# A change to a kernel

A Trainium2 kernel in Tile. Each change is traced through the code before it is run; then its result is given, and at the end why.

## The inputs

From the reference program:

~~~python
D_MODEL = 2048
BATCH = 1
SEQ = 512
DEPTH = 1
CHUNK = 64
MIX_WIDTH = D_MODEL
POOL_WIDTH = MIX_WIDTH // 2
POOL_WINDOWS = (2, 4, 8, 16)
POOL_GROUP = POOL_WIDTH // len(POOL_WINDOWS)
HGRN_WIDTH = MIX_WIDTH - POOL_WIDTH
HGRN_HEAD_DIM = 128
HGRN_HEADS = HGRN_WIDTH // HGRN_HEAD_DIM
IN_WIDTH = POOL_WIDTH + 4 * HGRN_WIDTH
D_FF = 4 * D_MODEL
EPS = 1e-6
kernel_name = "hybrid_pool_hgrn2_sandwich_block"
_drawn_inputs = setup_inputs
def setup_inputs(seed: int = 0) -> dict:
    key = jax.random.key(seed)
    ks = jax.random.split(key, 16)
    f32 = jnp.float32
    nrm = lambda k, s, sc: jax.random.normal(k, s, f32) * sc
    gain = lambda k, s: 1.0 + 0.05 * jax.random.normal(k, s, f32)
    return {
        "x": jax.random.normal(ks[0], (BATCH, SEQ, D_MODEL), f32),
        "w_in": nrm(ks[1], (DEPTH, D_MODEL, IN_WIDTH), D_MODEL ** -0.5),
        "pool_w": nrm(ks[2], (DEPTH, len(POOL_WINDOWS), POOL_GROUP, POOL_GROUP), POOL_GROUP ** -0.5),
        "pool_b": nrm(ks[3], (DEPTH, len(POOL_WINDOWS), POOL_GROUP), 0.02),
        "pool_scale": gain(ks[4], (DEPTH, POOL_WIDTH)),
        "lb_logits": nrm(ks[5], (DEPTH + 1, HGRN_WIDTH), 0.5),
        "hgrn_norm_w": gain(ks[6], (DEPTH, HGRN_WIDTH)),
        "w_out": nrm(ks[7], (DEPTH, MIX_WIDTH, D_MODEL), MIX_WIDTH ** -0.5),
        "norm_mix_pre": gain(ks[8], (DEPTH, D_MODEL)),
        "norm_mix_post": gain(ks[9], (DEPTH, D_MODEL)),
        "norm_mlp_pre": gain(ks[10], (DEPTH, D_MODEL)),
        "norm_mlp_post": gain(ks[11], (DEPTH, D_MODEL)),
        "w_mlp_in": nrm(ks[12], (DEPTH, D_MODEL, D_FF), D_MODEL ** -0.5),
        "w_mlp_out": nrm(ks[13], (DEPTH, D_FF, D_MODEL), D_FF ** -0.5),
    }
def setup_inputs(seed=0):
    import zlib
    import numpy as np
    out = dict(_drawn_inputs(seed))
    spreads = {}
    factors = {'pool_b': 5.34}
    for name, (base, spread) in spreads.items():
        noise = np.random.default_rng([zlib.crc32(name.encode()), seed]).standard_normal(out[name].shape)
        drawn = base * np.exp(spread * noise) if base else spread * noise
        out[name] = __import__('jax').numpy.asarray(drawn.astype(out[name].dtype))
    for name, factor in factors.items():
        out[name] = (out[name] * factor).astype(out[name].dtype)
    return out
~~~

## The kernel

This version passes the check below. Parts that the changes do not touch are left out, as marked.

~~~python
from contextlib import ExitStack
import concourse.bass as bass
import concourse.tile as tile
from concourse import mybir
from concourse.masks import make_identity
from concourse._compat import with_exitstack
F32 = mybir.dt.float32
F32R = mybir.dt.float32r
U32 = mybir.dt.uint32
AF = mybir.ActivationFunctionType
ALU = mybir.AluOpType
AX = mybir.AxisListType
PSUM = bass.MemoryType.PSUM
P = 128
T = 512
NT = T // P
D = 2048
DFF = 8192
HW = 1024
EPS = 1e-6
PAD = 16
LEVELS = (1, 2, 4, 8, 16, 32, 64)
# ... lines 23 to 43 left out
):
# ... lines 45 to 48 left out
    const = ctx.enter_context(tc.tile_pool(name="const", bufs=1))
    small = ctx.enter_context(tc.tile_pool(name="small", bufs=2))
    pairs = ctx.enter_context(tc.tile_pool(name="pairs", bufs=6))
    wraw = ctx.enter_context(tc.tile_pool(name="wraw", bufs=2))
    wspl = ctx.enter_context(tc.tile_pool(name="wspl", bufs=2))
    dram = ctx.enter_context(tc.tile_pool(name="dram", bufs=1, space=bass.MemoryType.DRAM))
    psg_pool = tc.tile_pool(name="psg", bufs=4, space=PSUM)
    psg = psg_pool.__enter__()
    pss_pool = tc.tile_pool(name="pss", bufs=4, space=PSUM)
    pss = pss_pool.__enter__()
    hg = tc.tile_pool(name="hg", bufs=1)
    hgp = hg.__enter__()
    late = {}
    def junk_tile(shape, name, kind=F32):
        if "tp2" in late:
            return late["tp2"].tile(shape, kind, tag="junk", bufs=1, name=name)
        return hgp.tile(shape, kind, tag="junk", bufs=2, name=name)
    x2_dram = dram.tile([T, D], F32, name="x2_dram")
    h1_dram = dram.tile([DFF // 512, 2, P, 4, 256], F32, name="h1_dram")
    mix_dram = dram.tile([2, 2, 2, P, 4, 256], F32, name="mix_dram")
    sum_dram = {(n2, i, e): dram.tile([P, 4, 512], F32, name=f"ws{n2}{i}{e}")
                for n2 in range(2) for e in range(2) for i in (5, 6, 4, 7)}
    ident = const.tile([P, P], F32, name="ident")
    make_identity(nc, ident)
    ones = const.tile([P, P], F32, name="ones")
    nc.gpsimd.memset(ones, 1.0)
    ones_r = hgp.tile([P, P], F32R, name="ones_r")
    nc.vector.tensor_copy(ones_r, ones)
    masks = {}
    for m in LEVELS[:-2]:
        nb = 64 // m
        mk = hgp.tile([P, nb, m], F32, tag="mask_all", name=f"mask{m}")
        nc.gpsimd.memset(mk, 1.0)
        nc.gpsimd.affine_select(out=mk, in_=mk, compare_op=ALU.is_ge, fill=0.0,
                                base=0, pattern=[[-2 * m, nb], [0, m]], channel_multiplier=1)
        nc.gpsimd.affine_select(out=mk, in_=mk, compare_op=ALU.is_ge, fill=0.0,
                                base=m - 1, pattern=[[2 * m, nb], [0, m]], channel_multiplier=-1)
        masks[m] = hgp.tile([P, 16 // m, m], F32, name=f"qmask{m}")
        for r in range(0, P, 32):
            nc.gpsimd.tensor_copy(masks[m][r:r + 32], mk[r:r + 32, r // (2 * m):(r + 32) // (2 * m)])
    near_id = hgp.tile([P, 32], F32, name="near_id")
    for r in range(0, P, 32):
        nc.gpsimd.tensor_copy(near_id[r:r + 32], ident[r:r + 32, r:r + 32])
    edge = {}
    for w in (2, 4, 8, 16):
        e = hgp.tile([P, w], F32, name=f"edge{w}")
        for c in range(w):
            nc.gpsimd.memset(e[:, c:c + 1], float(w) / float(c + 1))
        edge[w] = e
    voff = {"npre": 0, "mpre": 16, "hnw": 32, "pscale": 40, "lb0": 48, "lb1": 56, "pb": 64}
    vec = const.tile([P, 72], F32, name="vec")
    nc.sync.dma_start(vec, vecs)
    neg_hnw = const.tile([P, 8], F32, name="neg_hnw")
    nc.gpsimd.tensor_scalar(out=neg_hnw, in0=vec[:, 32:40], scalar1=-1.0, scalar2=None, op0=ALU.mult)
    eps_t = const.tile([P, 1], F32, name="eps_t")
    nc.vector.memset(eps_t, 4.0 * EPS)
    warm = const.tile([P, 1], F32, name="warm")
    nc.scalar.activation(out=warm, in_=ones[:, 0:1], func=AF.Sqrt)
    def vcol(nm, i):
        return vec[:, voff[nm] + i:voff[nm] + i + 1]
    def vcols(nm, n):
        return vec[:, voff[nm]:voff[nm] + n]
    def rsqrt_tiny(dst, m_ap, n):
        s = small.tile([P, n], F32, name="rs_s")
        nc.scalar.activation(out=s, in_=m_ap, func=AF.Sqrt)
        nc.vector.reciprocal(out=dst, in_=s)
        t = small.tile([P, n], F32, name="rs_t")
        nc.vector.tensor_tensor(out=t, in0=dst, in1=dst, op=ALU.mult)
        nc.vector.tensor_tensor(out=t, in0=t, in1=m_ap, op=ALU.mult)
        nc.vector.tensor_scalar(out=t, in0=t, scalar1=-0.5, scalar2=1.5, op0=ALU.mult, op1=ALU.add)
        nc.vector.tensor_tensor(out=dst, in0=dst, in1=t, op=ALU.mult)
    def mean_eps(dst, ss, n):
        nc.vector.tensor_scalar(out=dst, in0=ss, scalar1=1.0 / n, scalar2=EPS, op0=ALU.mult, op1=ALU.add)
    def row_bcast(dst, col):
# ... lines 123 to 126 left out
        else:
            parts, left = [small.tile([P, NT], F32R, name=f"rb_c{k}") for k in range(2)], ones_r
# ... lines 129 to 135 left out
        ps = pss.tile([P, T], F32, tag="s", name="rb_ps")
        for k, dg in enumerate(dgs):
            nc.tensor.matmul(ps, left, dg.rearrange("p a b -> p (a b)"), start=k == 0, stop=k == len(dgs) - 1)
        nc.scalar.copy(out=dst, in_=ps)
    class Clock:
        def __init__(self):
            self.tasks = []
        def add(self, gen, wait=0):
            self.tasks.append([wait, gen])
        def tick(self):
            for tk in list(self.tasks):
                if tk[0] > 0:
                    tk[0] -= 1
                if tk[0] == 0:
                    try:
                        tk[0] = next(tk[1])
                    except StopIteration:
                        self.tasks.remove(tk)
        def drain(self):
            while self.tasks:
                self.tick()
# ... lines 157 to 161 left out
    def w_dma(pieces=1):
        g = w_dma_gen(pieces)
        if pieces > 1:
            return g
        next(g, None)
    def w_dma_gen(pieces):
        i = wnext["dma"]
        if i >= len(wlist):
            if behind["dma"]:
                behind["dma"].pop(0)()
            return
        wnext["dma"] += 1
        ap, br, bc = wlist[i]
        raw = wraw.tile([P, 4, 512], F32, tag="raw", name=f"wr{i}")
        src = ap[br, bc]
        wtiles[i] = raw
        n = 4 // pieces
        for k in range(0, 4, n):
            nc.sync.dma_start(raw[:, k:k + n, :], src[:, k:k + n, :])
            yield
    def plain_block(n2, a, b, e):
        return w_out[2 + e if a == 1 else e, 2 * n2 + b - 1]
    def flat_block(t):
        return t.rearrange("p a b -> p (a b)")
    def sum_steps(n2):
        for i, src, plus in ((5, (1, 1), (1, 2)), (6, 5, (2, 2)), (4, 6, (2, 1)), (7, (2, 2), (1, 2))):
            for e in range(2):
                s_ = sum_dram[n2, src, e] if type(src) is int else plain_block(n2, *src, e)
                yield nc.sync.dma_start(flat_block(sum_dram[n2, i, e]), flat_block(s_), max_dma_last_dim=2048)
            for e in range(2):
                yield nc.gpsimd.dma_start(flat_block(sum_dram[n2, i, e]), flat_block(plain_block(n2, *plus, e)),
                                          accum_op=ALU.add, max_dma_last_dim=2048)
    def all_sums():
        for n2 in range(2):
            yield from sum_steps(n2)
    weight_sums = all_sums()
    def w_split_gen(pieces):
        i = wnext["split"]
        if i >= len(wlist):
            if behind["split"]:
                yield from behind["split"].pop(0)()
            return
        wnext["split"] += 1
        raw = wtiles[i]
        hi = wspl.tile([P, 4, 512], F32R, tag="hi", name=f"wh{i}")
        lo = wspl.tile([P, 4, 512], F32R, tag="lo", name=f"wl{i}")
# ... lines 208 to 216 left out
    def w_split(pieces=2):
        for _ in w_split_gen(pieces):
            pass
    def new_pair(nm):
        t = pairs.tile([P, 2, 4, 512], F32R, tag="pp", name=nm)
        return t[:, 0], t[:, 1]
    unit_no = [0]
    def take_unit():
        i = unit_no[0]
        unit_no[0] += 1
        while wnext["split"] <= i:
            w_split()
            w_dma()
        return wtiles.pop(i)
    def first_block(banks, act, w, kt):
        (ah, al), (wh, wl) = act, w
        for oi, (l, r) in enumerate(((wh, ah), (wh, al), (wl, ah))):
            for j in range(4):
                nc.tensor.matmul(banks[j], l[:, kt, j * P:(j + 1) * P], r[:, kt, :], start=oi == 0, stop=False)
# ... lines 236 to 248 left out
    def new_banks(name):
        return [psg.tile([P, 512], F32, tag="g", name=f"{name}_{j}") for j in range(4)]
# ... lines 251 to 339 left out
    NC = DFF // 512
    xT = [new_pair(f"xT{u}") for u in range(4)]
    ss_x = const.tile([P, NT, 2], F32, name="ss_x")
    rstd1 = const.tile([P, NT], F32, name="rstd1")
    rbc = const.tile([P, T], F32, name="rbc")
    xts = []
    for u in range(4):
        xt = hgp.tile([P, NT, 512], F32, tag=("Q", "K", "V", "ST")[u], name=f"xt{u}")
# ... lines 348 to 357 left out
    for k in range(2):
        xr = pairs.tile([P, 2, D], F32, tag="pp", name=f"xrow{k}")
        for t in range(2):
            x_rows.append(xr[:, t])
    def load_rows(*ts):
        for t in ts:
            nc.sync.dma_start(x_rows[t], x2d[t * P:(t + 1) * P, :])
    def keep_warm(n):
        ps = pss.tile([P, P], F32, tag="s", name="warm_ps")
        for _ in range(n):
            nc.tensor.matmul(ps, ident, ones, start=True, stop=True)
    keep_warm(10)
    def feed_x(u, kt):
        ph, pl = xT[u]
        src = xts[u][:, kt, :]
        gain = vcol("npre", u * 4 + kt)
        if (u, kt) == (0, 0):
            nc.vector.tensor_scalar(out=ph[:, kt, :], in0=src, scalar1=gain, scalar2=None, op0=ALU.mult)
        else:
            nc.scalar.activation(out=ph[:, kt, :], in_=src, func=AF.Copy, scale=gain)
        nc.vector.scalar_tensor_tensor(out=pl[:, kt, :], in0=src, scalar=gain, in1=ph[:, kt, :].bitcast(F32),
                                       op0=ALU.mult, op1=ALU.subtract)
    def norm1():
        for t in range(4):
            for h in range(2):
                half = x_rows[t][:, h * 1024:(h + 1) * 1024]
                nc.scalar.activation(out=half, in_=half, func=AF.Square, accum_out=ss_x[:, t, h:h + 1])
        ssr = small.tile([P, NT], F32, name="ssr")
        nc.vector.tensor_reduce(out=ssr, in_=ss_x, axis=AX.X, op=ALU.add)
        mean_eps(ssr, ssr, D)
        rsqrt_tiny(rstd1, ssr, NT)
        return row_bcast(rbc, rstd1)
    lbv = hgp.tile([P, 8], F32, name="lbv")
    nomlb = hgp.tile([P, 8], F32, name="nomlb")
    omlb = hgp.tile([P, 8], F32, name="omlb")
    def lower_bound_task():
        mx = small.tile([P, 8], F32, name="lb_mx")
        e0 = small.tile([P, 8], F32, name="lb_e0")
        e1 = small.tile([P, 8], F32, name="lb_e1")
# ... lines 397 to 407 left out
    MX = {}
    def mixed_room(nm):
        MX[nm] = pairs.tile([P, 2, 8, 256], F32R, tag="pp", name=f"mx{nm}")
    def mixed(i, e):
        nm, h = {(1, 0): ("12a", 0), (2, 0): ("12a", 1), (4, 0): ("4", 0), (4, 1): ("4", 1),
                 (1, 1): ("12b", 0), (2, 1): ("12b", 1)}[i, e]
        return MX[nm][:, :, 4 * h:4 * h + 4]
    def stash(c, q, k, src, scales, room=None):
        sg = (junk_tile([P, 512], "signed") if room is None else room).rearrange("p (t s) -> p t s", t=2)
        for t in range(2):
            nc.scalar.activation(out=sg[:, t], in_=src[:, t * 256:(t + 1) * 256], func=AF.Copy,
                                 scale=scales[(t + 1 + q) % 2])
        nc.scalar.dma_start(mix_dram[c, q].rearrange("t p k s -> p t k s")[:, :, k, :], sg)
    def pool_chunk(c, tags):
        st = {}
        UW = PAD + T
        def evac(j, bank):
            if j == 0:
                st["U"] = hgp.tile([P, 4, UW], F32, tag=tags[0], name=f"pu{c}")
                nc.gpsimd.memset(st["U"][:, :, 0:PAD], 0.0)
                st["pw"] = hgp.tile([P, 2, 2, 256], F32, tag="ST", name=f"pw{c}")
                nc.sync.dma_start(st["pw"], pool_w[0, 2 * c:2 * c + 2].rearrange("g (ct p) o -> p g ct o", p=P))
            if c:
                nc.vector.tensor_tensor(out=st["U"][:, j, PAD:], in0=bank, in1=rbc, op=ALU.mult)
            else:
                nc.scalar.copy(out=st["U"][:, j, PAD:], in_=bank)
        def task():
            U = st["U"]
# ... lines 436 to 439 left out
            A = hgp.tile([P, 4, UW], F32, tag=tags[1], name=f"pa{c}")
            B = hgp.tile([P, 4, UW], F32, tag=tags[2], name=f"pb{c}")
            def add(dst, src, sh, lo, sl):
                nc.vector.tensor_tensor(out=dst[:, sl, lo:], in0=src[:, sl, lo:], in1=src[:, sl, lo - sh:UW - sh],
                                        op=ALU.add)
            def diff(g, w, s):
                sl = slice(2 * g, 2 * g + 2)
                nc.vector.tensor_tensor(out=s[:, sl, PAD:PAD + w], in0=s[:, sl, PAD:PAD + w],
                                        in1=edge[w].unsqueeze(1).to_broadcast([P, 2, w]), op=ALU.mult)
                nc.vector.scalar_tensor_tensor(out=s[:, sl, PAD:], in0=s[:, sl, PAD:], scalar=1.0 / w,
                                               in1=U[:, sl, PAD:], op0=ALU.mult, op1=ALU.subtract)
            lo2, hi2 = slice(0, 2), slice(2, 4)
            pw = hgp.tile([P, 2, 2, 2, 256], F32R, tag="K", name=f"ps{c}")
# ... lines 453 to 457 left out
            def split(g, sl, s):
                nc.scalar.copy(out=dh, in_=s[:, sl, PAD:])
                nc.vector.tensor_tensor(out=dl, in0=s[:, sl, PAD:], in1=dh.bitcast(F32), op=ALU.subtract)
            def maps(g):
                for o in range(2):
                    ps = pss.tile([P, 512], F32, tag="s", name="pps")
                    for ct in range(2):
                        wh, wl = (pw[:, k, g, ct, o * P:(o + 1) * P] for k in range(2))
                        nc.tensor.matmul(ps, wh, dh[:, ct], start=ct == 0, stop=False)
                        nc.tensor.matmul(ps, wh, dl[:, ct], start=False, stop=False)
                        nc.tensor.matmul(ps, wl, dh[:, ct], start=False, stop=ct == 1)
                    j = 2 * g + o
                    y = U[:, j, PAD:]
                    nc.vector.tensor_scalar(out=y, in0=ps, scalar1=vcol("pb", 4 * c + j),
                                            scalar2=vcol("pscale", 4 * c + j), op0=ALU.add, op1=ALU.mult)
                    if c == 0:
# ... lines 474 to 508 left out
    class Hgrn:
        def __init__(self, c):
            self.c = c
        def evac_f(self, j, bank):
            if j == 0:
                self.F = hgp.tile([P, 4, T], F32, tag="F", name=f"F{self.c}")
            nc.vector.tensor_tensor(out=self.F[:, j, :], in0=bank, in1=rbc, op=ALU.mult)
        def gates(self):
            self.K = hgp.tile([P, 4, T], F32, tag="K", name=f"K{self.c}")
# ... lines 518 to 528 left out
        def evac_q(self, j, bank):
            if j == 0:
                self.Q = hgp.tile([P, 4, T], F32, tag="Q", name=f"Q{self.c}")
            nc.vector.tensor_tensor(out=self.Q[:, j, :], in0=bank, in1=rbc, op=ALU.mult)
            if j == 0:
                clock.add(chain(self.scores, self.states), 2)
        def evac_v(self, t, bank):
            if t == 0:
                self.V = hgp.tile([P, NT, 512], F32, tag="V", name=f"V{self.c}")
            nc.scalar.activation(out=self.V[:, t, :], in_=bank, func=AF.Copy, scale=rstd1[:, t:t + 1])
        def evac_g(self, t, bank):
            if t == 0:
                self.G = hgp.tile([P, NT, 512], F32, tag="K", name=f"G{self.c}")
            nc.scalar.activation(out=self.G[:, t, :], in_=bank, func=AF.Sigmoid, scale=rstd1[:, t:t + 1])
        def scores(self):
            F, Q, K = self.F, self.Q, self.K
            self.ST = hgp.tile([P, 4, NT, P], F32, tag="ST", name=f"ST{self.c}")
            self.near = hgp.tile([P, 4, NT, 32], F32, tag="near", name=f"near{self.c}")
            pr = hgp.tile([P, 4, T], F32, tag="V", name=f"pr{self.c}")
            def near_sums(pr, n):
                ps = pss.tile([P, 4, NT, n], F32, tag="s", name="cps")
                for h in range(4):
                    src = pr[:, h].rearrange("p (w r x) -> p r w x", w=NT, r=4)
                    for r in range(4):
                        rs = slice(32 * r, 32 * r + 32)
                        nc.tensor.matmul(ps[rs, h], ones[:, 0:32], src[:, r], start=True, stop=True)
                return ps.rearrange("p h w x -> p (h w) x")
            for hp in range(2):
                hs = slice(2 * hp, 2 * hp + 2)
# ... lines 558 to 567 left out
            self.merge_near(1, next1.unsqueeze(3))
            nc.gpsimd.memset(self.ST, 0.0)
            self.decay(1, slice(0, 4))
            yield 2
# ... lines 572 to 576 left out
        def level(self, m):
            Q, K = self.Q, self.K
# ... lines 579 to 582 left out
            for h in range(4):
                if h % nh == 0:
                    tiles.append(pss.tile([P, nh, NT, nb, i], F32, tag="s", name="lps"))
# ... lines 586 to 596 left out
            if m <= 16:
                self.merge_near(m, tiles[0].rearrange("p h w b i -> p (h w) b i"))
                return
            for k, ps in enumerate(tiles):
                dst = self.ST[:, nh * k:nh * k + nh].rearrange("p h w t -> p (h w) t")
                src = ps.rearrange("p h w b i -> p (h w) (b i)")
                for r in range(0, P, 2 * m):
                    rs = slice(r, r + m)
                    nc.scalar.copy(out=dst[rs, :, r + m:r + 2 * m], in_=src[rs])
        def merge_near(self, m, src):
            dst = self.near.rearrange("p h w (b two i) -> p (h w) b two i", two=2, i=m)
            nc.vector.copy_predicated(dst[:, :, :, 1, :],
                                      masks[m].bitcast(U32).unsqueeze(1).to_broadcast([P, 16, 16 // m, m]), src)
        def place_near(self):
            for r in range(0, P, 32):
                rs = slice(r, r + 32)
                nc.gpsimd.tensor_copy(self.ST[rs, :, :, rs].rearrange("p h w t -> p (h w) t"),
                                      self.near[rs].rearrange("p h w t -> p (h w) t"))
        def decay(self, m, hs):
            NB = (hs.stop - hs.start) * T // (2 * m)
            Qv, Kv, Fv = (x[:, hs].rearrange("p h (b two i) -> p (h b) two i", two=2, i=m)
                          for x in (self.Q, self.K, self.F))
            nc.vector.tensor_tensor(out=Qv[:, :, 1, :], in0=Qv[:, :, 1, :],
                                    in1=Fv[:, :, 0, m - 1:m].to_broadcast([P, NB, m]), op=ALU.mult)
            nc.vector.tensor_tensor(out=Kv[:, :, 0, :], in0=Kv[:, :, 0, :],
                                    in1=Fv[:, :, 1, m - 1:m].to_broadcast([P, NB, m]), op=ALU.mult)
            nc.vector.tensor_tensor(out=Fv[:, :, 1, m - 1:m], in0=Fv[:, :, 1, m - 1:m],
                                    in1=Fv[:, :, 0, m - 1:m], op=ALU.mult)
        def states(self):
            self.S = []
            kts = {}
            for h in range(5):
                if h < 4:
                    tp = pss.tile([P, NT, P], F32, tag="s", name="ktps")
                    for w in range(3):
                        nc.tensor.transpose(out=tp[:, w, :], in_=self.K[:, h, w * P:(w + 1) * P], identity=ident)
                    kts[h] = hgp.tile([P, 3, P], F32, tag="KT", bufs=2, name="kt")
                    nc.scalar.copy(out=kts[h], in_=tp[:, 0:3, :])
                if h:
                    g = h - 1
                    kv = pss.tile([P, NT, P], F32, tag="s", name="kvps")
# ... lines 638 to 640 left out
                    S = hgp.tile([P, 3, P], F32, tag=f"S{g}", name=f"S{self.c}_{g}")
# ... lines 642 to 648 left out
        def outputs(self):
            c = self.c
            ssh = small.tile([P, 4, NT], F32, name="ssh")
            for h in range(4):
                hs = slice(h * P, (h + 1) * P)
                po = pss.tile([P, NT, P], F32, tag="s", name="po")
# ... lines 655 to 665 left out
            rh = small.tile([P, 4, NT], F32, name="rh")
# ... lines 667 to 674 left out
            for h in range(4):
                ps = pss.tile([P, 512], F32, tag="s", name="ops")
                for w in range(NT):
                    nc.tensor.transpose(out=ps[:, w * P:(w + 1) * P], in_=self.G[:, w, h * P:(h + 1) * P],
                                        identity=ident)
                g = vcol("hnw", 4 * c + h)
                if c == 0:
                    a = mixed(1, 0)
                    nc.scalar.activation(out=a[:, 0, h], in_=ps[:, 0:256], func=AF.Copy, scale=g)
                    nc.vector.scalar_tensor_tensor(out=a[:, 1, h], in0=ps[:, 0:256], scalar=g,
                                                   in1=a[:, 0, h].bitcast(F32), op0=ALU.mult, op1=ALU.subtract)
                neg_g = neg_hnw[:, 4 * c + h:4 * c + h + 1]
                if c == 0:
                    stash(c, 0, h, ps, (g, neg_g), self.Q[:, h, :])
                else:
                    for i, scale, ts in ((6, neg_g, slice(0, 256)), (7, g, slice(256, 512))):
                        nc.scalar.activation(out=SR[1][:, TERM[i], h], in_=ps[:, ts], func=AF.Copy, scale=scale)
                yield 1
    hgr = [Hgrn(0), Hgrn(1)]
    pe0, pt0 = pool_chunk(0, ("F", "Q", "V"))
    pe1, pt1 = pool_chunk(1, ("F", "Q", "V"))
    evacs = {U0: pe0, U1: pe1}
    for c in range(2):
        evacs[(F0, F1)[c]] = hgr[c].evac_f
        evacs[(Q0, Q1)[c]] = hgr[c].evac_q
        evacs[(V0, V1)[c]] = hgr[c].evac_v
        evacs[(G0, G1)[c]] = hgr[c].evac_g
    def chain(*gens):
        for g in gens:
            yield from g()
    first = {}
    ss_m = const.tile([P, NT, 4], F32, name="ss_m")
    X, YZ, HI, LO, A = {}, {}, {}, {}, {}
    late["Y"], ring = [], []
    def late_pools():
        clock.drain()
        hg.__exit__(None, None, None)
        yp = ctx.enter_context(tc.tile_pool(name="yp", bufs=2))
        tp2 = ctx.enter_context(tc.tile_pool(name="tp2", bufs=3))
        late["tp2"], late["yp"] = tp2, yp
        late["Y"].append(yp.tile([P, NT, 1024], F32, tag="Y", name="YR"))
        ring.append(yp.tile([P, 2, 2, 4, 256], F32R, tag="Y", name="ring1"))
        YZ[0] = tp2.tile([P, 4, 512], F32, tag="big", bufs=1, name="YZ0")
        late["wpost"] = [tp2.tile([P, 1024], F32, tag="tmp", bufs=4, name=f"wpost{h}") for h in range(2)]
    def load_wpost(h):
        nc.sync.dma_start(late["wpost"][h], norm_mix_post[0:1, h * 1024:(h + 1) * 1024].broadcast_to([P, 1024]))
    def yrow(t, c0, c1):
        k = c0 // 1024
        return late["Y"][k][:, t, c0 - 1024 * k:c1 - 1024 * k]
    def half_root(y, m, ss):
        nc.scalar.activation(out=y, in_=ss, func=AF.Sqrt, scale=4.0 / D, bias=eps_t)
        nc.vector.tensor_scalar(out=m, in0=ss, scalar1=-4.0 / D, scalar2=-4.0 * EPS, op0=ALU.mult, op1=ALU.add)
        nc.vector.reciprocal(out=y, in_=y)
    def row_rstd(t):
        ss = small.tile([P, 1], F32, name="sst")
        m = small.tile([P, 1], F32, name="msq")
        y = small.tile([P, 1], F32, name="rt_y")
        r = small.tile([P, 1], F32, name="rt")
        nc.vector.tensor_reduce(out=ss, in_=ss_m[:, t, :], axis=AX.X, op=ALU.add)
        half_root(y, m, ss)
        nc.vector.scalar_tensor_tensor(out=r, in0=y, scalar=m, in1=y, op0=ALU.mult, op1=ALU.mult)
        nc.vector.scalar_tensor_tensor(out=r, in0=r, scalar=3.0, in1=y, op0=ALU.add, op1=ALU.mult)
        return r
    ss2 = const.tile([P, NT, 2], F32, name="ss2")
    rstd2 = const.tile([P, NT], F32, name="rstd2")
    def rows_rstd(t0):
        ss = small.tile([P, 2], F32, name="sst2")
        m = small.tile([P, 2], F32, name="msq2")
        y = small.tile([P, 2], F32, name="rt_y2")
        r = small.tile([P, 2], F32, name="rt2")
        nc.vector.tensor_reduce(out=ss, in_=ss_m[:, t0:t0 + 2, :], axis=AX.X, op=ALU.add)
        half_root(y, m, ss)
        nc.vector.tensor_tensor(out=r, in0=y, in1=y, op=ALU.mult)
        nc.vector.tensor_tensor(out=r, in0=r, in1=m, op=ALU.mult)
        nc.vector.scalar_tensor_tensor(out=r, in0=r, scalar=3.0, in1=y, op0=ALU.add, op1=ALU.mult)
        return [r[:, k:k + 1] for k in range(2)]
    def load_xr(i):
        xr = pairs.tile([P, 2, D], F32, tag="pp", name=f"xr{i}")
        for k in range(2):
            t = 2 * i + k
            nc.sync.dma_start(xr[:, k], x2d[t * P:(t + 1) * P, :])
            late["xr", t] = xr[:, k]
    def residual(t, us=range(4)):
        for u in us:
            cs = slice(u * 512, (u + 1) * 512)
            yv = yrow(t, cs.start, cs.stop)
            nc.vector.scalar_tensor_tensor(out=yv, in0=yv, scalar=late["rt", t // 2 * 2][t % 2],
                                           in1=late["xr", t][:, cs], op0=ALU.mult, op1=ALU.add)
    def keep_x2(t, hs=(0, 1)):
        n_out = (2, 2, 1, 0)[t]
        for h in hs:
            dst = out2d if h >= 2 - n_out else x2_dram
            nc.sync.dma_start(dst[t * P:(t + 1) * P, h * 1024:(h + 1) * 1024], late["Y"][h][:, t])
    def norm2_task():
        for group in (((0, 1), (0, 0)), ((1, 1), (1, 0)), ((2, 1), (3, 1)), ((2, 0),), ((3, 0),)):
            for t, h in group:
                yv = late["Y"][h][:, t]
                nc.scalar.activation(out=yv, in_=yv, func=AF.Square, accum_out=ss2[:, t, h:h + 1])
            yield 1
        ssr = small.tile([P, NT], F32, name="ssr")
        nc.vector.tensor_reduce(out=ssr, in_=ss2, axis=AX.X, op=ALU.add)
        mean_eps(ssr, ssr, D)
        rsqrt_tiny(rstd2, ssr, NT)
        yield from row_bcast(rbc, rstd2)
        late["rbc2"] = True
    NP = DFF // 1024
    ORDER = (1, 2, 5, 3, 6, 7, 4)
    order = [(0, 1), (0, 2), (1, 2)] + [(0, i) for i in ORDER[2:]] + [(1, i) for i in ORDER if i != 2]
    order += [(g, i) for g in range(2, 2 * NP) for i in ORDER]
    slots = [(g, i, q) for g, i in order for q in range(2)]
# ... lines 785 to 790 left out
    def w_block(g, a, b, q):
        if g < NP:
            return w_mlp_in[2 * (a - 1) + q, 2 * g + b - 1]
        return w_mlp_out[2 * (g - NP) + a - 1, 2 * q + b - 1]
    def load_x(x):
        if x < 4 * NP:
            nc.sync.dma_start(X[x % 3], w_block(x // 2, 1, 1, x % 2))
    def load_yz(n):
        if n < len(yz_blocks):
            nc.sync.dma_start(YZ[n % 2], w_block(*yz_blocks[n]))
    def split_gen(k):
# ... lines 802 to 814 left out
        if more:
            def add():
                nc.gpsimd.dma_start(raw, w_block(g, *more, q), accum_op=ALU.add)
            if k == 1:
                held.append(add)
# ... lines 820 to 825 left out
    held = []
    def w_split_all(k):
        for _ in split_gen(k):
            pass
    def begin_x(x):
        X[x] = wraw.tile([P, 4, 512], F32, tag="raw", name=f"X{x}")
        load_x(x)
    def new_act(i, pool=None, tag="pp"):
        A[i] = (pool or pairs).tile([P, 2, 8, 256], F32R, tag=tag, name=f"a{i}")
    def split_in(i, q, src, neg=False):
        a = A[i][:, :, 4 * q:4 * q + 4]
        if neg:
            nc.scalar.activation(out=a[:, 0], in_=src, func=AF.Copy, scale=-1.0)
            nc.vector.scalar_tensor_tensor(out=a[:, 1], in0=src, scalar=-1.0, in1=a[:, 0].bitcast(F32),
                                           op0=ALU.mult, op1=ALU.subtract)
        else:
            nc.scalar.copy(out=a[:, 0], in_=src)
            nc.vector.tensor_tensor(out=a[:, 1], in0=src, in1=a[:, 0].bitcast(F32), op=ALU.subtract)
    def to_sum(dst, src, op):
        nc.vector.tensor_tensor(out=dst, in0=dst, in1=src, op=op)
    RM = {}
    def raw_in(tp, kh, q):
        if (tp, kh) == (2, 2):
            if q not in RM:
                RM[q] = tp2.tile([P, 4, 256], F32, tag="tmp", bufs=4, name=f"A22{q}")
            return RM[q]
        return RM[tp, kh][:, 4 * q:4 * q + 4]
    def feed_in(tp, u, engine):
        dst = raw_in(tp, 1 + u // 2, u % 2)
        for k2 in range(2):
            ps = pss.tile([P, 2, 256], F32, tag="s", name="fps")
            for k in range(2):
                c = u * 512 + (2 * k2 + k) * P
                for t in range(2):
                    nc.tensor.transpose(out=ps[:, k, t * P:(t + 1) * P],
                                        in_=yrow(2 * tp - 2 + t, c, c + P), identity=ident)
            g0 = u * 4 + 2 * k2
            if engine == "act":
                for k in range(2):
                    nc.scalar.activation(out=dst[:, 2 * k2 + k], in_=ps[:, k], func=AF.Copy,
                                         scale=vcol("mpre", g0 + k))
            else:
                gain = vec[:, voff["mpre"] + g0:voff["mpre"] + g0 + 2].unsqueeze(2).to_broadcast([P, 2, 256])
                nc.vector.tensor_tensor(out=dst[:, 2 * k2:2 * k2 + 2], in0=ps, in1=gain, op=ALU.mult)
    SR = {}
    def load_terms(e, *terms):
        for i in terms:
            nc.sync.dma_start(SR[e][:, TERM[i]], mix_dram[e, *{7: (0, 1), 5: (1, 1), 6: (0, 0), 3: (1, 0)}[i]])
    TERM = {7: 0, 5: 1, 6: 2, 3: 3}
    def new_terms(e):
        SR[e] = pairs.tile([P, 4, 4, 256], F32, tag="pp", name=f"terms{e}")
    def add_term(e, i, j):
        nc.vector.tensor_tensor(out=SR[e][:, TERM[i]], in0=SR[e][:, TERM[i]], in1=SR[e][:, TERM[j]], op=ALU.add)
    def split_into(a, src, neg=False):
        if neg:
            nc.scalar.activation(out=a[:, 0], in_=src, func=AF.Copy, scale=-1.0)
            nc.vector.scalar_tensor_tensor(out=a[:, 1], in0=src, scalar=-1.0, in1=a[:, 0].bitcast(F32),
                                           op0=ALU.mult, op1=ALU.subtract)
        else:
            nc.scalar.copy(out=a[:, 0], in_=src)
            nc.vector.tensor_tensor(out=a[:, 1], in0=src, in1=a[:, 0].bitcast(F32), op=ALU.subtract)
    def split_plain(i):
        split_into(mixed(i, 1), SR[1][:, TERM[{1: 6, 2: 3, 4: 5}[i]]], i != 2)
    S, sums_made = {}, [0]
    def split_sum(n2, i, e):
        k = sums_made[0] % 2
        sums_made[0] += 1
        S[n2, i, e] = ring[-1][:, k]
        split_into(S[n2, i, e], SR[e][:, TERM[i]], i == 7)
    def first_sums():
        new_terms(0)
        load_terms(0, 7, 5, 6, 3)
        yield 3
        for i, j in ((5, 7), (7, 6), (6, 5), (3, 6)):
            add_term(0, i, j)
            yield 1
        ring.append(pairs.tile([P, 2, 2, 4, 256], F32R, tag="pp", name="ring0"))
        for i in (5, 3):
            split_sum(0, i, 0)
            yield 1
    first["sums"] = first_sums
    mslots = [(0, i, e) for e in range(2) for i in ORDER]
    mslots += [(1, i, e) for i in ORDER for e in range(2)]
    n_mix = len(mslots)
    def load_mix(m):
        n2, i, e = mslots[m]
        src = plain_block(n2, *{1: (1, 1), 2: (2, 1), 3: (2, 2)}[i], e) if i < 4 else sum_dram[n2, i, e]
        nc.sync.dma_start(MW[(m + 1) % 3], src)
    def mix_split_gen(m):
# ... lines 915 to 932 left out
    MW = {}
    def begin_mix(q):
        MW[1 - q] = X[1 - q] = wraw.tile([P, 4, 512], F32, tag="raw", name=f"X{1 - q}")
        if q == 0:
            MW[2] = hgp.tile([P, 4, 512], F32, tag="F", name="MZ")
            load_mix(0)
            load_mix(1)
        else:
            load_mix(2)
    behind["dma"] = [lambda: begin_mix(0), lambda: begin_mix(1)]
    def first_mix_split():
        HI[0] = wspl.tile([P, 4, 512], F32R, tag="hi", name="mh0")
        LO[0] = wspl.tile([P, 4, 512], F32R, tag="lo", name="ml0")
        return mix_split_gen(0)
# ... lines 947 to 961 left out
    HI[1] = wspl.tile([P, 4, 512], F32R, tag="hi", name="mh1")
    LO[1] = wspl.tile([P, 4, 512], F32R, tag="lo", name="ml1")
    oa, og = ([psg.tile([P, 512], F32, tag="g", name=f"o{nm}{h}") for h in range(2)] for nm in "ag")
    def products_mix(m, hook):
        n2, i, e = mslots[m]
        bank = oa if i in (1, 6, 7, 4) else og
        hi, lo = HI[m % 2], LO[m % 2]
        a = S[n2, i, e] if i in (5, 3, 6, 7) else mixed(i, e)
        begins, ends_ = i in (1, 2, 5) and (n2 == 0 or e == 0), n2 == 0 or e == 1
        for h in range(2):
            for kt in range(4):
# ... lines 973 to 977 left out
    def evac_half(m, h):
        n2, i, e = mslots[m]
        if n2 and e == 0:
            return
        bank = (oa if i in (1, 6, 7, 4) else og)[h]
        tp, b = {1: (1, 1), 2: (1, 1), 5: (2, 2), 3: (1, 2), 6: (1, 2), 7: (2, 2), 4: (2, 1)}[i]
        t, n = 2 * tp - 2 + h, 2 * n2 + b - 1
        yv = yrow(t, n * 512, (n + 1) * 512)
        second = n2 == 0 and e == 1
        src = bank
        if i in (1, 5, 3, 4) and not second:
            if m == 3:
                nc.vector.tensor_copy(yv, bank)
                return
            if i != 4 or n2 == 0:
                nc.scalar.copy(out=yv, in_=bank)
                return
        else:
            nc.vector.tensor_tensor(out=yv, in0=yv, in1=bank, op=ALU.subtract if i in (6, 7) else ALU.add)
            src = yv
        if (n2, e) == (0, 0) or (second and i not in (2, 6, 7, 4)):
            return
        def square_of():
            junk = junk_tile([P, 512], "junk")
            nc.scalar.activation(out=junk, in_=src, func=AF.Square, accum_out=ss_m[:, t, n:n + 1])
        if h == 0 or m == n_mix - 1:
            square_of()
        else:
            squares.append(square_of)
        wp = late["wpost"][n2][:, (b - 1) * 512:b * 512]
        def weigh():
            nc.vector.tensor_tensor(out=yv, in0=src, in1=wp, op=ALU.mult)
        if n2 and i == 4:
            weighs.insert(h, weigh)
        else:
            weighs.append(weigh)
    weighs, squares = [], []
    def run_weighs(most=8):
        for _ in range(min(most, len(weighs))):
            weighs.pop(0)()
    def yx_room():
        yx = pairs.tile([P, 2, 2048], F32, tag="pp", name="YX")
        X[2], YZ[1] = (yx[:, h].rearrange("p (a b) -> p a b", a=4) for h in range(2))
        RM[1, 1] = yx[:, 0].rearrange("p (a b) -> p a b", a=8)
        load_yz(1)
    def ru_room():
        ru = pairs.tile([P, 2, 8, 256], F32, tag="pp", name="RU")
        RM[2, 1], RM[1, 2] = ru[:, 0], ru[:, 1]
    def rstd_of(t0):
        late["rt", t0] = rows_rstd(t0)
    def begin_mixing():
        late["Y"].append(pairs.tile([P, NT, 1024], F32, tag="pp", name="YL"))
        new_terms(1)
        load_terms(1, 5, 3)
    def second_rooms():
        late_pools()
        MW[2] = YZ[0]
        load_mix(10)
        load_wpost(0)
    def second_terms():
        mixed_room("12b")
        split_plain(2)
        split_plain(1)
    def sum_step(*args):
        return lambda: split_sum(*args)
    def add_step(*args):
        return lambda: add_term(1, *args)
    def add_by_dma(i, j):
        nc.gpsimd.dma_start(SR[1][:, TERM[i]], SR[1][:, TERM[j]], accum_op=ALU.add)
    mplan = {
        0: ([begin_mixing], []),
        3: ([sum_step(0, 6, 0)], []),
        4: ([sum_step(0, 7, 0)], []),
        5: ([], [lambda: split_plain(4), lambda: add_by_dma(5, 7), lambda: add_by_dma(7, 6)]),
        6: ([second_terms, second_rooms], []),
        7: ([add_step(6, 5)], []),
        8: ([sum_step(0, 5, 1)], [add_step(3, 6)]),
        9: ([sum_step(0, 3, 1), lambda: load_wpost(1)], []),
        10: ([sum_step(0, 6, 1)], []),
        11: ([sum_step(0, 7, 1)], []),
        14: ([sum_step(1, 5, 0)], []),
        15: ([sum_step(1, 5, 1)], []),
        19: ([sum_step(1, 3, 0)], []),
        20: ([lambda: load_xr(0), sum_step(1, 3, 1)], []),
        21: ([sum_step(1, 6, 0)], []),
        22: ([sum_step(1, 6, 1)], []),
        23: ([sum_step(1, 7, 0)], []),
        24: ([sum_step(1, 7, 1), run_weighs, yx_room], []),
        25: ([lambda: load_xr(1), lambda: rstd_of(0)], [lambda: residual(0, (0, 1)), lambda: residual(1, (0, 1))]),
        26: ([lambda: new_act(1)], [lambda: residual(0, (2, 3)), lambda: residual(1, (2, 3)), ru_room]),
        27: ([lambda: feed_in(1, 0, "act"), lambda: split_first(0), lambda: split_first(1)],
             [lambda: feed_in(1, 1, "act"), lambda: split_in(1, 1, raw_in(1, 1, 1)), lambda: keep_x2(0),
              lambda: keep_x2(1)]),
    }
    def split_first(k2):
        ks = slice(2 * k2, 2 * k2 + 2)
        src, a = raw_in(1, 1, 0)[:, ks], A[1][:, :, ks]
        nc.scalar.copy(out=a[:, 0], in_=src)
        nc.vector.tensor_tensor(out=a[:, 1], in0=src, in1=a[:, 0].bitcast(F32), op=ALU.subtract)
    for m in range(n_mix):
        before, amid = mplan.get(m, ([], []))
        def mhook(h):
            if m < n_mix - 1:
                evac_half(m, h)
            if h == 0:
                for f in amid:
                    f()
            if m == n_mix - 1:
                evac_half(m, h)
            for _ in range((2 - 2 * h) if m in (3, 4) else 1):
                clock.tick()
# ... lines 1089 to 1099 left out
    PA, PG = og, oa
    def spl(i, q, tp, kh, neg=False):
        return lambda: split_in(i, q, raw_in(tp, kh, q), neg)
    def acc(dst, src, op, q):
        return lambda: to_sum(raw_in(*dst, q), raw_in(*src, q), op)
    def s7(q):
        return acc((1, 1), (2, 1), ALU.subtract, q)
    def s1(q):
        return acc((2, 1), (2, 2), ALU.subtract, q)
    def s2(q):
        return lambda: nc.vector.tensor_tensor(out=raw_in(2, 1, q), in0=raw_in(2, 2, q), in1=raw_in(1, 1, q),
                                               op=ALU.add)
    def s3(q):
        return acc((1, 2), (2, 1), ALU.subtract, q)
    def feed_step(tp, u, engine):
        return lambda: feed_in(tp, u, engine)
    tmp = {}
    def new_tmp(i):
        tmp[i] = tp2.tile([P, 4, 256], F32, tag="tmp", bufs=4, name=f"t{i}")
    def new_pm():
        PM.extend(pss.tile([P, 512], F32, tag="s", name=f"pm{h}") for h in range(2))
    def keep_pm():
        new_tmp("next")
        for h in range(2):
            nc.scalar.copy(out=tmp["next"][:, 2 * h:2 * h + 2], in_=PM[h].rearrange("p (a b) -> p a b", a=2))
    PM = []
    plan = {
        0: ([], [run_weighs, lambda: rstd_of(2), feed_step(1, 2, "act"), feed_step(1, 3, "dve")]),
        1: ([lambda: new_act(2), spl(2, 0, 1, 2)], [lambda: residual(2)]),
        2: ([spl(2, 1, 1, 2)], [lambda: residual(3), lambda: held.pop(0)(), lambda: clock.add(norm2_task(), 2)]),
        3: ([], [feed_step(2, 0, "act"), feed_step(2, 1, "act")]),
        4: ([feed_step(2, 2, "act"), feed_step(2, 3, "act"), s7(0), s1(0), new_pm],
# ... lines 1132 to 1175 left out
    def finish_in(i, tp, c):
        t = tmp[i]
        rb = rbc[:, (tp - 1) * 256:tp * 256].unsqueeze(1).to_broadcast([P, 4, 256])
        nc.vector.scalar_tensor_tensor(out=t, in0=t, scalar=0.0, in1=rb, op0=ALU.max, op1=ALU.mult)
        yield
        nc.scalar.activation(out=t, in_=t, func=AF.Square)
        nc.gpsimd.dma_start(h1_dram[c, tp - 1], t)
    def run_ends():
        for e in list(ends):
            if next(e, "end") == "end":
                ends.remove(e)
# ... lines 1187 to 1191 left out
        def half(banks, s_):
            if s_ is None:
                return banks[h].rearrange("p (a b) -> p a b", a=2)
            return banks[h][:, :, s_ * 256:(s_ + 1) * 256]
        def add(j, banks, sign=ALU.add, parts=(0, 1)):
            t = tmp[j][:, 2 * h:2 * h + 2]
            for s_ in (parts if wide else (None,)):
                nc.vector.tensor_tensor(out=t, in0=t, in1=half(banks, s_), op=sign)
        def take(j, banks):
            nc.scalar.copy(out=tmp[j][:, 2 * h:2 * h + 2], in_=half(banks, 0 if wide else None))
            if wide:
                add(j, banks, parts=(1,))
# ... lines 1204 to 1239 left out
    M = {}
    n_in = 14 * NP
    last_in = n_in - 14
    def begin_out(d):
        if d == 1:
            M["r"] = pairs.tile([P, 2, 2, 4, 256], F32, tag="pp", name="r")
            load_r(0)
        elif d == 3:
            M["12"] = pairs.tile([P, 2, 2, 4, 256], F32R, tag="pp", name="o12")
            AO[1], AO[2] = M["12"][:, 0], M["12"][:, 1]
        elif d == 5:
            t = pairs.tile([P, 2, 2, 4, 256], F32R, tag="pp", name="o53")
            AO[5], AO[3] = t[:, 0], t[:, 1]
        elif d == 7:
            M["y1"] = yp.tile([P, 2, D], F32, tag="Y", name="YT1")
        elif d == 9:
            M["y2"] = pairs.tile([P, 2, D], F32, tag="pp", name="YT2")
        elif d == 11:
            t = pairs.tile([P, 2, 2, 4, 256], F32R, tag="pp", name="o67")
            AO[6], AO[7] = t[:, 0], t[:, 1]
        elif d == 13:
            t = yp.tile([P, 2, 2, 4, 256], F32R, tag="Y", name="o4")
            AO[4] = t[:, 0]
    AO = {}
    def load_r(p):
        if p < NP:
            for h in range(2):
                nc.sync.dma_start(M["r"][:, h].rearrange("p a j t -> p a (j t)"),
                                  h1_dram[2 * p + h].rearrange("a p j t -> p a (j t)"))
    def r_block(tp, kh):
        return M["r"][:, kh - 1, tp - 1]
    def split_a(i, src):
        a = AO[i]
        nc.scalar.copy(out=a[:, 0], in_=src)
        nc.vector.tensor_tensor(out=a[:, 1], in0=src, in1=a[:, 0].bitcast(F32), op=ALU.subtract)
    SO = {}
    def sum_a(dst, a, b, op):
        if dst not in SO:
            SO[dst] = tp2.tile([P, 4, 256], F32, tag="tmp", bufs=4, name=f"S{dst}")
        nc.vector.tensor_tensor(out=SO[dst], in0=a if a is not None else SO[1 - dst],
                                in1=b if b is not None else SO[1 - dst], op=op)
# ... lines 1281 to 1299 left out
    def run_pend(k, most=2):
        for _ in range(most):
            if pend and pend[0][3] <= k:
                p, i, f, _at = pend.pop(0)
                f()
                if i:
                    ready.add((p, i))
    for k in range(n_in):
        g = slots[k][0]
        before, amid = plan.get(k, ([], []))
        def hook(n):
            if n == 0:
                if "rbc2" in late:
                    run_ends()
            if n == 1:
                evac_in(k, 0)
                for f in amid:
                    f()
# ... lines 1318 to 1329 left out
        if k == n_first - 1:
# ... lines 1331 to 1333 left out
            psm_pool = tc.tile_pool(name="psm", bufs=1, space=PSUM, reuse_waits="tile")
            psm = psm_pool.__enter__()
            ps_in = [psm.tile([P, 2, 512], F32, name=f"ps{q}") for q in range(4)]
            PA, PG = ps_in[2:4], ps_in[0:2]
    psm_pool.__exit__(None, None, None)
    pso_pool = tc.tile_pool(name="pso", bufs=1, space=PSUM, reuse_waits="tile")
    pso = pso_pool.__enter__()
    al = [pso.tile([P, 2, 512], F32, name=f"al{q}") for q in range(2)]
    ga = [pso.tile([P, 2, 512], F32, name=f"ga{q}") for q in range(2)]
    def products(k, hk=None):
        g, i, q = slots[k]
        bank = (al if i in (1, 6, 7, 4) else ga)[q]
        a, hi, lo = AO[i], HI[k % 2], LO[k % 2]
        for h, kt in hk or [(h, kt) for kt in range(4) for h in range(2)]:
            ts = slice(h * P, (h + 1) * P)
            for oi, (l, r) in enumerate(((0, hi), (0, lo), (1, hi))):
                nc.tensor.matmul(bank[h] if type(bank) is list else bank[:, h, :], a[:, l, kt, ts], r[:, kt, :],
                                 start=i in (1, 2, 5) and kt == 0 and oi == 0,
                                 stop=kt == 3 and oi == 2, skip_group_check=True)
    TARGET = {1: (1, 1, 1), 2: (1, 1, 1), 5: (2, 2, 1), 3: (1, 2, 1), 6: (1, 2, -1), 7: (2, 2, -1), 4: (2, 1, 1)}
    FIRST, LAST = (1, 5, 3, 4), (2, 6, 7, 4)
    def y_rows(t):
        return M["y1" if t < 2 else "y2"][:, t % 2]
# ... lines 1357 to 1372 left out
            def rest():
                for h in range(2):
                    square(2 * tp - 2 + h, n)
                wp = M["wpost"][:, cs].unsqueeze(1).to_broadcast([P, 2, 512])
                nc.vector.tensor_tensor(out=yv, in0=yv, in1=wp, op=ALU.mult)
            later.append(rest)
    def square(t, n):
        junk = junk_tile([P, 512], "junk")
        nc.scalar.activation(out=junk, in_=y_rows(t)[:, n * 512:(n + 1) * 512], func=AF.Square,
                             accum_out=ss_m[:, t, n:n + 1])
    def run_later():
        for f in later:
            f()
        later.clear()
    later = []
    def add_scaled(t, c0, src, factor):
        y = y_rows(t)[:, c0:c0 + 1024]
        for part, at in src:
            nc.scalar.activation(out=y[:, at], in_=part, func=AF.Copy, scale=factor)
        nc.gpsimd.dma_start(out2d[t * P:(t + 1) * P, c0:c0 + 1024], y, accum_op=ALU.add)
    def tail(k):
        rt = {}
        def cols(n):
            return slice(n * 512, (n + 1) * 512)
        def src(t, n):
            return M["yw", n][:, t % 2] if n in (0, 2) else y_rows(t)[:, cols(n)]
        def add_bank(t, n):
            y = y_rows(t)[:, cols(n)]
            nc.vector.tensor_tensor(out=y, in0=y, in1=al[n // 2][t % 2], op=ALU.add)
        def weigh(t, n):
            nc.vector.tensor_tensor(out=M["yw", n][:, t % 2], in0=y_rows(t)[:, cols(n)], in1=M["wpost"][:, cols(n)],
                                    op=ALU.mult)
        def whole(t, n):
            nc.vector.scalar_tensor_tensor(out=y_rows(t)[:, cols(n)], in0=src(t, n), scalar=rt[t],
                                           in1=M["xs", t][:, cols(n)], op0=ALU.mult, op1=ALU.add)
        def store(t, n0, n1, queue):
            cs = slice(n0 * 512, n1 * 512)
            queue.dma_start(out2d[t * P:(t + 1) * P, cs], y_rows(t)[:, cs])
        def rows_of(h, kts):
            return [(h, kt) for kt in kts]
        products(k, rows_of(0, range(4)))
        products(k, rows_of(1, (0, 1)))
        w_split_all(k + 1)
        steps.pop(0)()
        steps.pop(0)()
        evac_out(k - 1)
        add_bank(2, 0)
# ... lines 1420 to 1447 left out
    def load_xs(t, tl):
        M["xs", t] = tl
        w = D if t == 3 else D // 2
        nc.sync.dma_start(tl[:, 0:w], x2_dram[t * P:(t + 1) * P, 0:w])
    def flat(tl):
        return tl.rearrange("p a b c -> p (a b c)")
    base = len(slots) - 14
    steps = []
    for k in range(n_in, len(slots) - 2):
        g, i, q = slots[k]
        assert (g - NP, i) in ready
        if k == base:
            pso_pool.__exit__(None, None, None)
            pso = ctx.enter_context(tc.tile_pool(name="psl", bufs=1, space=PSUM, reuse_waits="tile"))
            al = [[pso.tile([P, 512], F32, name=f"la{q}{h}") for h in range(2)] for q in range(2)]
            ga = [pso.tile([P, 2, 512], F32, name=f"lg{q}") for q in range(2)]
# ... lines 1464 to 1474 left out
        elif d == 4:
# ... lines 1476 to 1478 left out
            for n in (0, 2):
                M["yw", n] = tp2.tile([P, 2, 512], F32, tag="tmp", bufs=4, name=f"yw{n}")
        if d == 10:
            factors = rows_rstd(0)
            for t in range(2):
                for c0 in (0, 1024):
                    steps.append(lambda t=t, c0=c0: add_scaled(
                        t, c0, ((y_rows(t)[:, c0:c0 + 1024], slice(0, 1024)),), factors[t]))
            steps.pop(0)()
        elif d == 11:
            steps.pop(0)()
            break
        evac_out(k)
    tail(len(slots) - 2)
_INS = ['x', 'w_in', 'pool_w', 'pool_b', 'pool_scale', 'lb_logits', 'hgrn_norm_w', 'w_out',
        'norm_mix_pre', 'norm_mix_post', 'norm_mlp_pre', 'norm_mlp_post', 'w_mlp_in', 'w_mlp_out']
def kernel(**inputs):
# ... lines 1496 to 1500 left out
    for name in _INS:
# ... lines 1502 to 1507 left out
        args.append(nc.dram_tensor(f"in_{name}", a.shape, mybir.dt.from_np(a.dtype), kind="ExternalInput").ap())
# ... lines 1509 to 1511 left out
    for name, a in (("x_t", x_t), ("vecs", np.ascontiguousarray(np.concatenate(cols).T))):
        arrays[f"in_{name}"] = a
        args.append(nc.dram_tensor(f"in_{name}", a.shape, mybir.dt.from_np(a.dtype), kind="ExternalInput").ap())
    args.append(nc.dram_tensor("out_0", (1, T, D), F32, kind="ExternalOutput").ap())
# ... lines 1516 to 1520 left out
~~~

## The check

Each version is built for the chip and then run in the instruction-level simulator with its race detector on. The run must end, and the outputs must be finite and agree with the reference within bounds. A version can fail by a data race, a semaphore race, a deadlock, NaN or inf, wrong values, a read of memory that it has not written, or a refusal by the build. The simulator fills memory that was never written with NaN and refuses most reads of bytes that still belong to an earlier tile. Tile gives a tile its slot at its first write; tiles of one tag take their slots in the order in which the code first writes them, while other ready work may be reordered; a deadlock over slots is found when the kernel is built. The race detector takes semaphore waits and drains, with what follows from them, as order. Queue order serves between TensorE's matmuls and transposes, except in the row-tile case below; on another engine it does not order a compute instruction's write after an earlier compute instruction's read, whatever the distance. It also counts as data races, when nothing orders them, two engines on one PSUM bank and 32-partition quadrant, reads included; two matmuls from different row tiles of one tiling mode into one bank and quadrant; and two Pool instructions in which different Q7 cores both read or both write the same 16 partitions, the cores being counted from each operand's start partition. A wait on an engine's compute instruction covers its earlier compute instructions. Most reads of SBUF or PSUM bytes last written under another tensor's name are refused, padding included.

## Change 1, to the kernel above

~~~diff
--- before.py
+++ after.py
@@ -689,6 +689,9 @@
                 else:
                     for i, scale, ts in ((6, neg_g, slice(0, 256)), (7, g, slice(256, 512))):
                         nc.scalar.activation(out=SR[1][:, TERM[i], h], in_=ps[:, ts], func=AF.Copy, scale=scale)
+                    SR["early"] = self.Q[:, :, 0:256]
+                    nc.vector.scalar_tensor_tensor(out=self.Q[:, h, 0:256], in0=ps[:, 256:512], scalar=g,
+                                                   in1=SR[1][:, TERM[5], h], op0=ALU.mult, op1=ALU.add)
                 yield 1
     hgr = [Hgrn(0), Hgrn(1)]
     pe0, pt0 = pool_chunk(0, ("F", "Q", "V"))
@@ -1036,22 +1039,28 @@
         load_wpost(0)
     def second_terms():
         mixed_room("12b")
+        split_plain(1)
         split_plain(2)
-        split_plain(1)
+        add_early()
     def sum_step(*args):
         return lambda: split_sum(*args)
     def add_step(*args):
         return lambda: add_term(1, *args)
-    def add_by_dma(i, j):
-        nc.gpsimd.dma_start(SR[1][:, TERM[i]], SR[1][:, TERM[j]], accum_op=ALU.add)
+    def add_early():
+        t = SR[1][:, TERM[6]]
+        nc.vector.tensor_tensor(out=t, in0=t, in1=SR.pop("early"), op=ALU.add)
+    def keep_early():
+        nc.gpsimd.dma_start(SR[1][:, TERM[5]], SR["early"])
+    def seventh_sum():
+        nc.gpsimd.dma_start(SR[1][:, TERM[7]], SR[1][:, TERM[6]], accum_op=ALU.add)
     mplan = {
         0: ([begin_mixing], []),
         3: ([sum_step(0, 6, 0)], []),
         4: ([sum_step(0, 7, 0)], []),
-        5: ([], [lambda: split_plain(4), lambda: add_by_dma(5, 7), lambda: add_by_dma(7, 6)]),
+        5: ([seventh_sum], [lambda: split_plain(4), keep_early]),
         6: ([second_terms, second_rooms], []),
-        7: ([add_step(6, 5)], []),
-        8: ([sum_step(0, 5, 1)], [add_step(3, 6)]),
+        7: ([add_step(3, 6)], []),
+        8: ([sum_step(0, 5, 1)], []),
         9: ([sum_step(0, 3, 1), lambda: load_wpost(1)], []),
         10: ([sum_step(0, 6, 1)], []),
         11: ([sum_step(0, 7, 1)], []),
~~~

### Trace

1. The diff, hunk by hunk.
- `outputs`, c == 1: per head h, `SR["early"]` names `self.Q[:, :, 0:256]`, and a VectorE op writes `self.Q[:, h, 0:256]` from PSUM `ps[:, 256:512]` (tag "s") and `SR[1][:, TERM[5], h]`.
- `second_terms`: `split_plain(1)` now precedes `split_plain(2)`, then `add_early()`.
- `add_by_dma` goes. New: `add_early` (T6 += early, VectorE), `keep_early` (plain Pool DMA early → T5), `seventh_sum` (Pool DMA T7 += T6).
- `mplan`: m=5 before gets `seventh_sum`; m=5 amid keeps `split_plain(4)` and gains `keep_early`; m=7 before becomes `add_step(3, 6)`; m=8 loses its amid step.

2. Values before the change. From `outputs`, T6 = -A0 (`neg_g`, columns 0:256) and T7 = A1 (`g`, columns 256:512). `load_terms(1, 5, 3)` brings two stashed blocks, T5 = L5 and T3 = L3. The old order was 5 += 7, 7 += 6, 6 += 5, 3 += 6, giving T5 = L5+A1, T7 = A1-A0, T6 = L5+A1-A0, T3 = L3+L5+A1-A0. The plain blocks came from unsummed terms: `split_plain(4)` from L5, `split_plain(2)` from L3, `split_plain(1)` from -A0.

3. Values after the change. early = g·ps[256:512] + T5 = A1+L5. m=5 before: T7 = A1 + (-A0). m=5 amid: `split_plain(4)` reads L5, then `keep_early` sets T5 = A1+L5. m=6: `split_plain(1)` reads T6 = -A0, `split_plain(2)` reads T3 = L3, then `add_early` sets T6 = -A0+A1+L5. m=7: T3 = L3 + T6. All four equal step 2 up to fp32 rounding. Consumers follow: `sum_step(0, 5, 1)` at 8, 3 at 9, 6 at 10, 7 at 11. The later (1, i, 1) sums read the same final values.

4. Is T5 loaded when the new VectorE op reads it? `begin_mixing` runs `new_terms(1)` and then `load_terms(1, 5, 3)` as one step. `outputs` for c == 1 already writes `SR[1][:, TERM[i], h]`, which needs `SR[1]` to exist, so its trace position is after that step and hence after the T5 load. Tile's read-after-write tracking supplies the wait. Closed.

5. Have all four heads been traced when `seventh_sum` runs at m=5 before, earlier than the old amid place? In `mhook`, `for f in amid: f()` precedes `clock.tick()` within h == 0. So the printed hook does no tick between m=5's before list and its amid list. The old DMA steps read T7 and T6 over all four heads at that amid place. If a head had been missing there, the passing version would have read unwritten T7. The partly left-out `products_mix` and the left-out lines 1089 to 1099 place the calls; no printed line puts another tick between. Even at m=4, `2 - 2 * h` gives two ticks at h=0 and none at h=1, so the last tick is well before. Thus heads 0 to 3 of T6, T7 and early are written.

6. Is `self.Q` free for reuse, and still the owner of its slot? The first loop over heads in `outputs` (partly left out) forms `po`; the last loop transposes `self.G`. For c == 0 the last loop already passes `self.Q[:, h, :]` as the stash room, which overwrites all of Q per head, so this method does not need Q after its first loop. The new write mirrors that for half the columns, and head h touches only row h.
The other tag-"Q" tiles are `xt0`, `pa0`, `pa1` and `Q0`. Could `pa1` take the slot after Q1? The loads of T5 and T3 read `mix_dram[1, 1]`, which the c == 0 and c == 1 `stash(c, 0, ...)` call in `outputs` does not produce; the pool task is the remaining producer, so it has to be traced before m=0. Its `pw` tile has tag "K", the slot of `G1`, and `G1` is read by the last loop after m=0. So `ps1` precedes `G1`. The block order itself is not printed, but no printed line makes a tag-"Q" tile after Q1; `MZ` takes tag "F". Nothing printed turns the question into a fault.

7. Does the late life of Q collide with the exit of `hg`? `late_pools` calls `hg.__exit__` in `second_rooms`, the second function of m=6's before list. `second_terms` is first and contains `add_early`, the last reader; `keep_early` was traced at m=5. Both accesses are therefore accessors before the release, and tiles placed over those bytes (`YR`, `ring1`, `YZ0`, `wpost`) wait for them. `SR.pop("early")` comes after `keep_early` in the trace, so the key exists for both.

8. Legality of the new VectorE op. in0 is PSUM, in1 SBUF, out SBUF, all fp32 and [P, 256]; `scalar=g` is a [P, 1] column. The Trainium skill's PSUM page allows at most one tensor input from PSUM, and there is one. The same page raises a collision for ScalarE and VectorE reading one bank at once. Here ScalarE reads `ps` twice and VectorE once, all one tile, and Tile serializes same-bank pairs of engines within a tensor. The c == 0 branch has that same pair on `ps`. All SBUF operands start at partition 0, so no quadrant mismatch arises.

9. The DMAs. `seventh_sum` is fp32 to fp32 accumulate from Pool, the engine that the skill's DMA page requires for accumulate. `keep_early` copies [P, 4, 256] with 1 KiB runs, partitions outermost, no cast. Orders needed: T6 read by `seventh_sum` before `add_early` writes T6; T5 read by `split_plain(4)` and by the four VectorE ops before `keep_early` writes T5. Each pair is on ordinary tiles in trace order, so Tile emits waits on the DMA's or engine's semaphore. The two DMAs touch T6/T7 and Q/T5, with no shared bytes.

10. Same-engine write after read: `split_plain(1)`'s VectorE subtract reads T6 and then `add_early` writes T6 on VectorE. Queue order would not suffice, but Tile tracks write-after-read and removes the sync burden; `add_early` is not in a critical section. `add_step(3, 6)` after `split_plain(2)`'s VectorE read of T3 is the same shape of dependency.

11. Slots and deadlock. No tile is added. `ps` is held one VectorE read longer, and that read waits on the T5 load, traced earlier and dependent on the pool stash, traced earlier still. VectorE also waits for the `SR[1]` slot, but the load of T5 takes that slot first, and every release it needs is from earlier work. No edge points forward. `mixed_room("12b")` is unchanged, and products (0, 1, 1) at m=7 and (0, 2, 1) at m=8 both follow the swapped splits.

12. Weighing. The sums agree algebraically, each old value is read before being overwritten, and the before/amid shift crosses no tick. The riskiest new access is the write and late read of `self.Q`; it is closed by `add_early()` standing in `second_terms`, ahead of `hg.__exit__`, with the c == 0 stash showing Q is dead by then. The remaining uncertainty is the unprinted block order. The forecast is a pass.

Verdict before the run: it passes the check (chance of passing: 86 in 100).

### Result

The version passed the check. It also gave the right result on a Trainium2 chip.

## Why change 1 passed

A near version deadlocked:

~~~text
DeadlockException: Deadlock detected!
Tile mx12b_4206 (needed by I-4207, InstActivation from kernel.py::884) is waiting for a slot of tag 'pp' of pool 'pairs' (bufs=6); all of that tag's slots are held by YL_3912, mx12a_655, mx4_604, ring0_3834, terms0_3727, terms1_3913.
If the tiles on a line above must be live at the same time, raise bufs= for their tag or give some of them another tag.
  line 1525, in kernel: with tile.TileContext(nc) as tc:
~~~

From that version to this one:

~~~diff
--- before.py
+++ after.py
@@ -895,6 +895,5 @@
         sums_made[0] += 1
         S[n2, i, e] = ring[-1][:, k]
-        src = SR["early"] if (n2, i, e) == (0, 5, 1) else SR[e][:, TERM[i]]
-        split_into(S[n2, i, e], src, i == 7)
+        split_into(S[n2, i, e], SR[e][:, TERM[i]], i == 7)
     def first_sums():
         new_terms(0)
@@ -1059,7 +1058,8 @@
         3: ([sum_step(0, 6, 0)], []),
         4: ([sum_step(0, 7, 0)], []),
-        5: ([seventh_sum], [lambda: split_plain(4), keep_early, sum_step(0, 5, 1)]),
+        5: ([seventh_sum], [lambda: split_plain(4), keep_early]),
         6: ([second_terms, second_rooms], []),
         7: ([add_step(3, 6)], []),
+        8: ([sum_step(0, 5, 1)], []),
         9: ([sum_step(0, 3, 1), lambda: load_wpost(1)], []),
         10: ([sum_step(0, 6, 1)], []),
~~~

The easiest break was slot room for `mx12b`. Six `pairs` slots of tag "pp" are held by `YL`, `mx12a`, `mx4`, `ring0`, `terms0` and `terms1`, and five are needed later: for instance, `sum_step(1, 5, 0)` reads `terms0` at m=14, and the n2 = 1 products use `mx12a` and `mx4` again. Only `ring0` can leave. Here its last split is `sum_step(0, 7, 0)` at m=4, read by the products of m=5, so it frees before `mx12b` is needed at m=7.

The near version put `sum_step(0, 5, 1)` in m=5's amid list. `second_rooms` had not yet appended `ring1`, so `S[n2, i, e] = ring[-1][:, k]` took a part of `ring0`, read only by the products of m=9. `mx12b` then waits for `ring0`, whose release needs m=9's matmuls. These stand in TensorE order behind m=7's, which need `mx12b`. The message names `mx12b` waiting and `ring0` among the holders; the cycle itself is worked out from the code. The line `8: ([sum_step(0, 5, 1)], [])` keeps the split after m=6, in `ring1`.

The trace in hindsight. The forecast was right, but step 11 missed the nearest risk. It said "No tile is added" and "`mixed_room("12b")` is unchanged", true, yet never asked which "pp" slot `mx12b` takes or when `ring0` dies; step 12 named `self.Q` as riskiest instead. Steps 2, 3 and 7 decided the values and the life of Q.

False in step 6: "the c == 0 and c == 1 `stash(c, 0, ...)` call"; `outputs` stashes only under `if c == 0`. T5 and T3 still come from `mix_dram[1, 1]`, which `outputs` never writes.

Steps 5 and 6 rested partly on left-out lines (hook calls, block order). The pass settles the doubt on Q's slot for this build; the chip result was also right.

To carry over. When a change moves the moment a split is made, find which ring tile `ring[-1]` is at that moment, then check that its last reader comes before the first use of any tile waiting for its slot.
